# A change to a kernel

A Trainium2 kernel in Tile for eight cores. Each change is traced through the code before it is run; then its result is given, and at the end why.

## The inputs

From the reference program:

~~~python
D_MODEL = 1024
BATCH = 1
SEQ = 1024
DEPTH = 2
N_META = 16
CONV_CH = 512
CONV_K = 31
ATT_HEADS = 8
HEAD_DIM = 64
ATT_WIDTH = ATT_HEADS * HEAD_DIM
IDX_HEADS = 8
IDX_DIM = 64
TOPK_MAX = 256
Q_BLOCK = 128
ROPE_THETA = 10000.0
AB_SPLIT_WIDTHS = (CONV_CH, CONV_CH, ATT_WIDTH, ATT_WIDTH, ATT_WIDTH, IDX_HEADS * IDX_DIM, IDX_DIM, IDX_HEADS)
RNN_WIDTH = 1280
RNN_BLOCKS = 10
RNN_BLOCK_W = RNN_WIDTH // RNN_BLOCKS
RNN_CONV_K = 4
RG_C = 8.0
N_GROUPS = 4
EXPERTS_PER_GROUP = 8
N_EXPERTS = N_GROUPS * EXPERTS_PER_GROUP
TOP_K_INNER = 2
D_EXPERT = 512
EXPERT_BLOCK = 128
LN_EPS = 1e-5
DN_ALPHA = (2 * DEPTH) ** 0.25
DN_BETA = (8 * DEPTH) ** -0.25
N_EVEN = (DEPTH + 1) // 2
N_ODD = DEPTH // 2
kernel_name = 'hybrid_conv_dsa_rglru_hmoe'
~~~

The reference program's inputs, by name, type and shape, before any split over the cores:

~~~text
x: bfloat16 [1, 1024, 1024]
meta_tokens: bfloat16 [16, 1024]
ab_w_in: bfloat16 [1, 1024, 3144]
ab_conv_w: bfloat16 [1, 31, 512]
ab_conv_b: bfloat16 [1, 512]
ab_ln_g: bfloat16 [1, 512]
ab_ln_b: bfloat16 [1, 512]
ab_w_out: bfloat16 [1, 1024, 1024]
c_w_in: bfloat16 [1, 1024, 2560]
c_conv_w: bfloat16 [1, 4, 1280]
c_conv_b: bfloat16 [1, 1280]
c_gate_a_w: bfloat16 [1, 10, 128, 128]
c_gate_a_b: bfloat16 [1, 1280]
c_gate_x_w: bfloat16 [1, 10, 128, 128]
c_gate_x_b: bfloat16 [1, 1280]
c_lambda: bfloat16 [1, 1280]
c_w_out: bfloat16 [1, 1280, 1024]
moe_router_group_w: bfloat16 [2, 1024, 4]
moe_router_group_b: bfloat16 [2, 4]
moe_router_expert_w: bfloat16 [2, 1024, 32]
moe_router_expert_b: bfloat16 [2, 32]
moe_w_gate: bfloat16 [2, 32, 1024, 512]
moe_w_up: bfloat16 [2, 32, 1024, 512]
moe_w_down: bfloat16 [2, 32, 512, 1024]
ln_mix_g: bfloat16 [2, 1024]
ln_mix_b: bfloat16 [2, 1024]
ln_ffn_g: bfloat16 [2, 1024]
ln_ffn_b: bfloat16 [2, 1024]
~~~

## The kernel

This version passes the check below. Parts that the changes do not touch are left out, as marked.

~~~python
import numpy as np
import concourse.bass as bass
from concourse import mybir
from concourse.kernels.custom_comms.mesh import tile_mesh_allgather_device, tile_mesh_alltoall_device
BF = mybir.dt.bfloat16
F = mybir.dt.float32
I32 = mybir.dt.int32
ALU = mybir.AluOpType
ACT = mybir.ActivationFunctionType
AX = mybir.AxisListType
RG = [list(range(8))]
ALPHA = float(4.0 ** 0.25)
NEG = -1.0e30
ES = 12288
def input_shard_spec():
    return {"x": (None, ("core_a", "core_b", "hbm"), None)}
def _consts():
    import ml_dtypes
    p = np.arange(128)
    ident = np.eye(128, dtype=np.float32)
    sw = np.where(p % 64 < 32, p + 32, p - 32)
# ... lines 22 to 28 stand in the diff
    small[:, 12] = p
    small[:, 16:25] = np.arange(9)
    small[:, 26:30] = 128.0 * np.arange(4) + 1
    small[:, 32:48] = np.where(np.arange(16)[None] <= (p % 16)[:, None], 0.0, NEG)
    small[:, 48:64] = 0.5 ** (1 + np.arange(16))
    inv = (10000.0 ** (-2.0 * np.arange(32, dtype=np.float32) / 64)).astype(np.float32)
    rows = []
    for r in range(8):
        pos = np.concatenate([16 + 128 * r + np.arange(128), np.arange(16)]).astype(np.float32)
        ang = pos[None, :] * inv[p % 32][:, None]
        sg = np.where(p % 64 < 32, -1.0, 1.0)[:, None]
        thr = (128.0 * r + p)[:, None]
        rows.append(np.concatenate([np.cos(ang), np.sin(ang) * sg, thr], axis=1))
    return np.ascontiguousarray(g), np.ascontiguousarray(small), np.ascontiguousarray(np.stack(rows), dtype=np.float32)
def kernel(tc, ins, outs):
    nc = tc.nc
    V, S, G, PE, SY = nc.vector, nc.scalar, nc.gpsimd, nc.tensor, nc.sync
    pid = nc.partition_id()
    gnp, snp, rnp = _consts()
    gtab = nc.inline_tensor(gnp, name="k_gtab")
    stab = nc.inline_tensor(snp, name="k_stab")
    rtab = nc.inline_tensor(rnp, name="k_rtab")
    NIT = 15
    import contextlib
    with contextlib.ExitStack() as top:
# ... lines 54 to 61 stand in the diff
        yds = [nc.dram_tensor("k_yd%d" % l, [1040, 1024], BF) for l in range(2)]
        small = pp.tile([128, 64], F, name="small")
        smallb = pp.tile([128, 32], BF, name="smallb")
        onec = pp.tile([128, 16], F, name="onec")
        eps = pp.tile([128, 1], F, name="eps")
        mhalf = pp.tile([128, 1], F, name="mhalf")
        V.memset(eps[:], 1e-5)
        V.memset(mhalf[:], -0.5)
        wr = pp.tile([128, 2, 8, 36], BF, name="wr")
        brw = pp.tile([128, 2, 36], BF, name="brw")
        pay = pp.tile([128, 1088], BF, name="pay")
        payM = pp.tile([16, 1088], BF, name="payM")
        hT = pp.tile([128, 8, 144], BF, name="hT")
        lg = pp.tile([128, 2, 1024], BF, name="lg")
        def load_w(dst, src):
# ... lines 77 to 108 stand in the diff
            psp = st.enter_context(tc.psum_pool(name="m0p", bufs=2))
            def sct():
                return psp.tile([128, 1536], F, name="sc")
            def mit():
                return psp.tile([128, 512], F, name="mi")
            xo = m0.tile([128, 1024], BF, name="xo")
            xm = m0.tile([16, 1024], BF, name="xm")
            wk = m0.tile([128, 8, 136], BF, name="wk")
# ... lines 117 to 119 left out
            SY.dma_start(out=xo[:], in_=ins["x"][0])
            SY.dma_start(out=wk[:, :, 64:136], in_=w_in[:, :, 3072:3144])
            S.dma_start(out=cst[:], in_=gtab[:, :])
            S.dma_start(out=xm[:], in_=ins["meta_tokens"][:, :])
            S.dma_start(out=rt[:], in_=rtab[bass.ds(pid, 1)].rearrange("o p n -> p (o n)"))
            S.dma_start(out=cwr[0:31, :], in_=ins["ab_conv_w"][0])
            for i, nm in enumerate(("ab_conv_b", "ab_ln_g", "ab_ln_b")):
                S.dma_start(out=cwr[31 + i:32 + i, :], in_=ins[nm][0:1, :])
            offs = (1536, 2048, 2560, 1024, 0, 512)
            for c in range(4):
                load_w(wq[:, c], w_in[:, :, offs[c]:offs[c] + 512])
            io1152 = Wbig[:, 22224:24304].bitcast(F)
            G.iota(io1152, pattern=[[1, 1040]], base=0, channel_multiplier=0, allow_small_or_imprecise_dtypes=True)
            G.iota(io16[:], pattern=[[1, 640]], base=1, channel_multiplier=0, allow_small_or_imprecise_dtypes=True)
# ... lines 134 to 146 left out
            cat = m0.tile([128, 8, 144], BF, name="cat")
            xT = hT
            tp = mit()[:].bitcast(BF).rearrange("p (a b) -> p a b", a=8)
# ... lines 150 to 152 left out
            tp = mit()[:].bitcast(BF).rearrange("p (a b) -> p a b", a=8)
# ... lines 154 to 163 left out
            cvf = m0.tile([128, 4, 3], F, name="cvf")
# ... lines 165 to 273 left out
            acc = m0.tile([128, 1040], F, name="acc")
# ... lines 275 to 286 left out
            for half in range(2):
                pg, pa = mit(), mit()
# ... lines 289 to 306 left out
            sq = m0.tile([128, 4, 174], F, name="sq")
# ... lines 308 to 310 left out
            for i in range(2):
                pc = mit()
# ... lines 313 to 393 left out
            def smax(ps):
# ... lines 395 to 397 left out
                sm = wp.tile([128, 1], F, name="sm")
# ... lines 399 to 401 left out
            def pvo(h, ps, pb, sm):
                pT = wp.tile([128, 9, 128], BF, name="pT")
                tpa = mit()[:].bitcast(BF).rearrange("p (a b) -> p a b", a=8)
                for j in range(8):
                    PE.transpose(tpa[:, j], pb[:, j * 128:(j + 1) * 128], identb)
                tpb = ps[:, 1152:1216].bitcast(BF)
                PE.transpose(tpb[0:16, :], pb[:, 1024:1040], identb)
                V.tensor_copy(pT[:, 0:6], tpa[:, 0:6])
                S.copy(pT[:, 6:8], tpa[:, 6:8])
                S.copy(pT[0:16, 8], tpb[0:16, :])
                po = ps[:, 1280:1344]
                for j in range(8):
                    PE.matmul(po, lhsT=pT[:, j], rhs=KVa[:, j, 640 + h * 64:640 + (h + 1) * 64], start=(j == 0), stop=False)
                PE.matmul(po, lhsT=pT[0:16, 8], rhs=vm[:, h * 64:(h + 1) * 64], start=False, stop=True)
                V.tensor_scalar(out=oown[:, h * 64:(h + 1) * 64], in0=po, scalar1=sm[:], scalar2=None, op0=ALU.mult)
            cur = qk(0)
            for h in range(8):
                pb, sm = smax(cur)
                nxt_ = qk(h + 1) if h < 7 else None
                pvo(h, cur, pb, sm)
                if h == 0:
                    conv_mean()
                if h == 3:
                    conv_out()
                cur = nxt_
            tpa = mit()[:].bitcast(BF).rearrange("p (a b) -> p a b", a=8)
            for j in range(4):
                PE.transpose(tpa[:, j], oown[:, j * 128:(j + 1) * 128], identb)
# ... lines 430 to 449 stand in the diff
                    PE.transpose(tp[:, k, 0:16], srcM[:, k * 128:(k + 1) * 128], identb[0:16, 0:16])
                V.tensor_copy(hT[:, :, 128:144], tp[:, :, 0:16])
        def route(wp, psp, l, rows, c0, Gout):
            n = "%d" % rows
            pl = psp.tile([128, 36], F, name="pl")
            for k in range(8):
                PE.matmul(pl[0:rows, :], lhsT=hT[:, k, c0:c0 + rows], rhs=wr[:, l, k, :], start=(k == 0), stop=(k == 7))
            L = wp.tile([rows, 36], F, name="L" + n)
            V.tensor_tensor(out=L[:], in0=pl[0:rows, :], in1=brw[0:rows, l], op=ALU.add)
            mx = wp.tile([rows, 1], F, name="mx" + n)
            V.tensor_reduce(out=mx[:], in_=L[:, 0:4], axis=AX.X, op=ALU.max)
            tg = wp.tile([rows, 4], F, name="tg" + n)
            V.tensor_scalar(out=tg[:], in0=L[:, 0:4], scalar1=mx[:], scalar2=None, op0=ALU.subtract)
            eg = wp.tile([rows, 4], F, name="eg" + n)
            gp = wp.tile([rows, 1], F, name="gp" + n)
            S.activation(out=eg[:], in_=tg[:], func=ACT.Exp, accum_out=gp[:])
            tg2 = wp.tile([rows, 4], F, name="tg2" + n)
            V.tensor_scalar(out=tg2[:], in0=tg[:], scalar1=0.0, scalar2=NEG, op0=ALU.is_lt, op1=ALU.mult)
            el = wp.tile([rows, 4, 8], F, name="el" + n)
            V.tensor_tensor(out=el[:], in0=L[:, 4:36].rearrange("p (a b) -> p a b", a=4), in1=tg2[:].unsqueeze(2).to_broadcast([rows, 4, 8]), op=ALU.add)
            m8 = wp.tile([rows, 8], F, name="m8" + n)
            elf = el[:].rearrange("p a b -> p (a b)")
            V.max(m8[:], elf)
            dd = wp.tile([rows, 1], F, name="dd" + n)
            V.tensor_tensor(out=dd[:], in0=m8[:, 0:1], in1=m8[:, 1:2], op=ALU.subtract)
            gg = wp.tile([rows, 3], F, name="gg" + n)
            S.activation(out=gg[:, 0:1], in_=dd[:], func=ACT.Tanh, scale=0.5)
# ... lines 477 to 479 left out
            V.scalar_tensor_tensor(out=gg[:, 2:3], in0=gp[:], scalar=2.0, in1=gg[:, 1:2], op0=ALU.mult, op1=ALU.subtract)
            t1 = wp.tile([rows, 32], F, name="rt1" + n)
            t2 = wp.tile([rows, 32], F, name="rt2" + n)
# ... lines 483 to 485 left out
            V.tensor_copy(Gout[:, 0:32], t1[:])
            V.tensor_tensor(out=Gout[:, 32:64], in0=t1[:], in1=Gout[:, 0:32], op=ALU.subtract)
        def allgather(out, in_, pattern):
            with tc.collective(replica_groups=RG, shared_outs=[out], sems=1) as cc:
                (recv,) = cc.sems
                inc = cc.remote_dma_broadcast_einops(out, in_, remote_sem=recv, repeat=pattern)
                cc.wait_inc(recv, 16, acquire=[out])
        def moe(l, nxt):
# ... lines 494 to 499 stand in the diff
                wp = st.enter_context(tc.sbuf_pool(name="moew%d" % l, bufs=1))
                OH = mp.tile([128, 9, 640], BF, name="OH", offset=0)
                xg = mp.tile([128, 5, 1024], BF, name="xg", offset=11520)
                XT = mp.tile([128, 5, 8, 128], BF, name="XT", offset=21760)
                yb = mp.tile([128, 5, 1024], BF, name="yb", offset=32768)
                RC = mp.tile([128, 8, 1024], BF, name="RC", offset=0)
                RM = mp.tile([16, 8, 1024], BF, name="RM", offset=16384)
                Gall = wp.tile([128, 9, 64], BF, name="Gall")
# ... lines 508 to 514 left out
                G.tensor_copy(aux[:, :, 0:1], smallb[:, 12:13].unsqueeze(1).to_broadcast([128, 9, 1]))
                G.tensor_copy(aux[:, :, 1:2], smallb[:, 16:25].unsqueeze(2))
                if meta:
                    G.memset(Gall[:, 8, :], 0.0)
                with tc.psum_pool(name="r%d" % l, bufs=1) as psp:
                    allgather(hd[0:1024, :].rearrange("(r p) f -> p r f", p=128), pay[:, 0:1024], "R p f -> S p R f")
                    make_hT(psp, pay[:, 0:1024], None)
                    route(wp, psp, l, 128, 0, pay[:, 1024:1088])
                    tile_mesh_allgather_device(tc, Gall[:, 0:8, :], pay[:, 1024:1088], "R p f -> S p R f", replica_groups=RG)
                    if meta:
# ... lines 525 to 579 left out
                    V.tensor_tensor(out=sb_[:, :, 0:nt], in0=pos[:, :, 0:nt], in1=small[:, 26:30].unsqueeze(2).to_broadcast([128, 4, nt]), op=ALU.add)
# ... lines 581 to 583 left out
                    V.tensor_reduce(out=sid[:, 0:nt], in_=sa[:, :, 0:nt].rearrange("p e t -> p t e"), axis=AX.X, op=ALU.add)
                    for t in range(nt):
                        V.tensor_scalar(out=OH[:, t], in0=io16[:], scalar1=sid[:, t:t + 1], scalar2=None, op0=ALU.is_equal)
                    def slots(wx, pt, nb, n):
                        tq = wx.tile([128, nb, 5], F, name="tq" + n)
                        V.tensor_copy(tq[:], pt[:])
                        tok = wx.tile([128, nb], F, name="tok" + n)
                        V.scalar_tensor_tensor(out=tok[:], in0=tq[:, :, 1], scalar=128.0, in1=tq[:, :, 0], op0=ALU.mult, op1=ALU.add)
                        ti = wx.tile([128, nb], I32, name="ti" + n)
                        V.tensor_copy(ti[:], tok[:])
                        gate = wx.tile([128, nb], F, name="gate" + n)
                        V.tensor_tensor(out=gate[:], in0=tq[:, :, 2], in1=tq[:, :, 3], op=ALU.add)
                        ts = wx.tile([128, nb], F, name="ts" + n)
                        V.tensor_scalar(out=ts[:], in0=tq[:, :, 4], scalar1=-4096.0, scalar2=4096.0, op0=ALU.mult, op1=ALU.add)
                        si = wx.tile([128, nb], I32, name="si" + n)
# ... lines 599 to 607 stand in the diff
                def scatter(src, si, b):
                    G.indirect_dma_start(out=yd[:, :], out_offset=bass.IndirectOffsetOnAxis(ap=si[:, b:b + 1].bitcast(mybir.dt.uint32), axis=0), in_=src, in_offset=None,
                                         bounds_check=1039, oob_is_err=False)
                def transp(psp, src, dst):
                    tp = psp.tile([128, 8, 128], BF, name="tpx")
                    for k in range(8):
# ... lines 614 to 630 stand in the diff
                            PE.matmul(py[:, c * 512:(c + 1) * 512], lhsT=hb[:, i], rhs=Wbig[:, bass.ds(ebase + 8192 + i * 1024 + c * 512, 512)], start=(i == 0), stop=(i == 3))
# ... lines 632 to 639 stand in the diff
                            V.tensor_scalar(out=ict[:], in0=ict[:], scalar1=1.0, scalar2=None, op0=ALU.add)
                            px2, qx2, exi2 = extra_sel(wx)
                            V.scalar_tensor_tensor(out=px2[:, :, 0:nt], in0=px2[:, :, 0:nt], scalar=1.0, in1=qx2[:, :, 0:nt], op0=ALU.add, op1=ALU.mult)
                            sid2 = wx.tile([128, 9], F, name="sid2")
                            V.tensor_reduce(out=sid2[:, 0:nt], in_=px2[:, :, 0:nt].rearrange("p e t -> p t e"), axis=AX.X, op=ALU.add)
                            for t in range(nt):
                                V.tensor_scalar(out=OH[:, t, 0:128], in0=io16[:, 0:128], scalar1=sid2[:, t:t + 1], scalar2=None, op0=ALU.is_equal)
                            pt2 = psp.tile([128, 1, 5], F, name="pt2")
                            for t in range(nt):
                                PE.matmul(pt2[:, 0], lhsT=OH[:, t, 0:128], rhs=aux[:, t, :], start=(t == 0), stop=(t == nt - 1))
                            ti2, gate2, si2 = slots(wx, pt2, 1, "x")
                            lxg = yb[:, 0]
# ... lines 652 to 808 stand in the diff
~~~

## The check

Each version is built for the chip and then run in the instruction-level simulator with its race detector on. The run must end, and the outputs must be finite and agree with the reference within bounds. A version can fail by a data race, a semaphore race, a deadlock, NaN or inf, wrong values, a read of memory that it has not written, or a refusal by the build. The simulator fills memory that was never written with NaN and refuses most reads of bytes that still belong to an earlier tile. Tile gives a tile its slot at its first write; tiles of one tag take their slots in the order in which the code first writes them, while other ready work may be reordered; a deadlock over slots is found when the kernel is built.

## Change 1, to the kernel above

~~~diff
--- before.py
+++ after.py
@@ -22,7 +22,8 @@
     perm = np.zeros((128, 128), np.float32)
     perm[sw, p] = 1
     U = (p[:, None] < p[None, :]).astype(np.float32)
-    g = np.concatenate([ident, perm, U], axis=1).astype(ml_dtypes.bfloat16)
+    hi = np.float32(np.float32(ALPHA).astype(ml_dtypes.bfloat16))
+    g = np.concatenate([ident, perm, U, ident * hi, ident * (np.float32(ALPHA) - hi)], axis=1).astype(ml_dtypes.bfloat16)
     small = np.zeros((128, 64), np.float32)
     small[:, 0:8] = 128.0 * np.arange(1, 9)
     small[:, 8:12] = np.arange(4)
@@ -54,8 +55,9 @@
         pp = top.enter_context(tc.sbuf_pool(name="persist", bufs=1))
         Wbig = pp.tile([128, 4 * ES], BF, name="Wbig")
         Wo = pp.tile([128, 10240], BF, name="Wo")
-        cst = pp.tile([128, 384], BF, name="cst")
+        cst = pp.tile([128, 640], BF, name="cst")
         identb, permb, Ub = cst[:, 0:128], cst[:, 128:256], cst[:, 256:384]
+        aIs = (cst[:, 384:512], cst[:, 512:640])
         onesb = pp.tile([128, 128], BF, name="onesb")
         io16 = pp.tile([128, 640], mybir.dt.float16, name="io16")
         hds = [nc.dram_tensor("k_hd%d" % l, [1040, 1024], BF) for l in range(2)]
@@ -77,32 +79,45 @@
             SY.dma_start(out=dst, in_=src)
         wq = Wbig[:, 2 * ES:4 * ES].rearrange("p (c k n) -> p c k n", c=6, k=8)
         w_in = ins["ab_w_in"][0].rearrange("(k p) n -> p k n", p=128)
-        def expert_dma(l, j):
+        def expert_dma(l, j, parts=(0, 1, 2)):
             base = j * ES
-            for i, nm in enumerate(("moe_w_gate", "moe_w_up")):
-                load_w(Wbig[:, base + i * 4096: base + (i + 1) * 4096].rearrange("p (k n) -> p k n", k=8),
-                       ins[nm][l, bass.ds(pid + 8 * j, 1)].rearrange("o (k p) n -> p (o k) n", p=128))
-            load_w(Wbig[:, base + 8192: base + 12288].rearrange("p (k n) -> p k n", k=4),
-                   ins["moe_w_down"][l, bass.ds(pid + 8 * j, 1)].rearrange("o (k p) n -> p (o k) n", p=128))
+            for i in parts:
+                load_w(Wbig[:, base + i * 4096: base + (i + 1) * 4096].rearrange("p (k n) -> p k n", k=(8, 8, 4)[i]),
+                       ins[("moe_w_gate", "moe_w_up", "moe_w_down")[i]][l, bass.ds(pid + 8 * j, 1)].rearrange("o (k p) n -> p (o k) n", p=128))
         def load_ln(gn, bn, l):
             SY.dma_start(out=lg[:, 0], in_=ins[gn][l].partition_broadcast(128))
             SY.dma_start(out=lg[:, 1], in_=ins[bn][l].partition_broadcast(128))
-        def ln_rows(wp, rows, res, ps, hb, y=None):
-            n = "%d" % rows
+        def residual(ps, rows, res):
+            for c in range(2):
+                for i in range(2):
+                    PE.matmul(ps[0:rows, c * 512:(c + 1) * 512], lhsT=aIs[i][0:rows, 0:rows], rhs=res[:, c * 512:(c + 1) * 512], start=(i == 0), stop=False)
+        def ln_rows(wp, ps, hb, y=None):
             if y is None:
-                y = wp.tile([rows, 1024], F, name="y" + n)
-            y_ = y[:, :]
-            V.scalar_tensor_tensor(out=y_, in0=res, scalar=ALPHA, in1=ps, op0=ALU.mult, op1=ALU.add)
-            bs = wp.tile([rows, 2, 6], F, name="bs" + n)
+                y = wp.tile([128, 1024], F, name="y128")[:]
+            bs = wp.tile([128, 2, 6], F, name="bs128")
             for i in range(2):
-                V.bn_stats(bs[:, i], y_[:, i * 512:(i + 1) * 512])
-            mv = wp.tile([rows, 2], F, name="mv" + n)
+                V.bn_stats(bs[:, i], ps[:, i * 512:(i + 1) * 512])
+            mv = wp.tile([128, 2], F, name="mv128")
             V.bn_aggr(mv[:], bs[:].rearrange("p a b -> p (a b)"))
-            rsd = wp.tile([rows, 1], F, name="rsd" + n)
-            G.tensor_tensor(out=rsd[:], in0=mv[:, 1:2], in1=eps[0:rows], op=ALU.add)
-            G.tensor_tensor(out=rsd[:], in0=rsd[:], in1=mhalf[0:rows], op=ALU.pow)
-            V.scalar_tensor_tensor(out=y_, in0=y_, scalar=mv[:, 0:1], in1=lg[0:rows, 0], op0=ALU.subtract, op1=ALU.mult)
-            V.scalar_tensor_tensor(out=hb, in0=y_, scalar=rsd[:], in1=lg[0:rows, 1], op0=ALU.mult, op1=ALU.add)
+            rsd = wp.tile([128, 1], F, name="rsd128")
+            G.tensor_tensor(out=rsd[:], in0=mv[:, 1:2], in1=eps[:], op=ALU.add)
+            G.tensor_tensor(out=rsd[:], in0=rsd[:], in1=mhalf[:], op=ALU.pow)
+            V.scalar_tensor_tensor(out=y, in0=ps[:, 0:1024], scalar=mv[:, 0:1], in1=lg[:, 0], op0=ALU.subtract, op1=ALU.mult)
+            for i in range(2):
+                V.scalar_tensor_tensor(out=hb[:, i * 512:(i + 1) * 512], in0=y[:, i * 512:(i + 1) * 512], scalar=rsd[:], in1=lg[:, 1, i * 512:(i + 1) * 512], op0=ALU.mult, op1=ALU.add)
+        def ln_meta(wp, ps, hb, y):
+            q = wp.tile([16, 4], F, name="lnm")
+            S.activation(out=y, in_=ps, func=ACT.Identity, accum_out=q[:, 0:1])
+            G.tensor_scalar(out=q[:, 1:2], in0=q[:, 0:1], scalar1=-1.0 / 1024, scalar2=None, op0=ALU.mult)
+            S.activation(out=hb, in_=y, func=ACT.Square, bias=q[:, 1:2], accum_out=q[:, 2:3])
+            G.tensor_scalar(out=q[:, 2:3], in0=q[:, 2:3], scalar1=1.0 / 1024, scalar2=1e-5, op0=ALU.mult, op1=ALU.add)
+            G.tensor_tensor(out=q[:, 2:3], in0=q[:, 2:3], in1=mhalf[0:16], op=ALU.pow)
+            G.tensor_tensor(out=q[:, 3:4], in0=q[:, 1:2], in1=q[:, 2:3], op=ALU.mult)
+            S.activation(out=y, in_=y, func=ACT.Identity, scale=q[:, 2:3], bias=q[:, 3:4])
+            G.tensor_tensor(out=y, in0=y, in1=lg[0:16, 0], op=ALU.mult)
+            G.tensor_tensor(out=hb, in0=y, in1=lg[0:16, 1], op=ALU.add)
+        def hold(dst, src):
+            G.tensor_copy(dst, src)
         with contextlib.ExitStack() as st:
             m0 = st.enter_context(tc.sbuf_pool(name="m0", bufs=1))
             wp = st.enter_context(tc.sbuf_pool(name="m0w", bufs=2))
@@ -430,20 +445,23 @@
             V.tensor_copy(cat[:, 4:8, 0:128], tpa[:, 0:4])
             wov = Wo[:, 0:8192].rearrange("p (k n) -> p k n", k=8)
             po, pom = sct(), sct()
+            residual(po, 128, xo[:])
             for c in range(2):
                 for k in range(8):
-                    PE.matmul(po[:, c * 512:(c + 1) * 512], lhsT=cat[:, k, 0:128], rhs=wov[:, k, c * 512:(c + 1) * 512], start=(k == 0), stop=(k == 7))
+                    PE.matmul(po[:, c * 512:(c + 1) * 512], lhsT=cat[:, k, 0:128], rhs=wov[:, k, c * 512:(c + 1) * 512], start=False, stop=(k == 7))
+            residual(pom, 16, xm[:])
             for c in range(2):
                 for k in range(8):
-                    PE.matmul(pom[0:16, c * 512:(c + 1) * 512], lhsT=cat[:, k, 128:144], rhs=wov[:, k, c * 512:(c + 1) * 512], start=(k == 0), stop=(k == 7))
-            ln_rows(m0, 128, xo[:], po[:, 0:1024], pay[:, 0:1024], acc[:, 0:1024])
-            ln_rows(m0, 16, xm[:], pom[0:16, 0:1024], payM[:, 0:1024], Wo[0:16, 8192:10240].bitcast(F))
+                    PE.matmul(pom[0:16, c * 512:(c + 1) * 512], lhsT=cat[:, k, 128:144], rhs=wov[:, k, c * 512:(c + 1) * 512], start=False, stop=(k == 7))
+            ln_rows(m0, po, pay[:, 0:1024], acc[:, 0:1024])
+            ln_meta(m0, pom[0:16, 0:1024], payM[:, 0:1024], Wo[0:16, 8192:10240].bitcast(F))
         def make_hT(psp, srcO, srcM):
             if srcO is not None:
                 tp = psp.tile([128, 8, 128], BF, name="tph")
                 for k in range(8):
                     PE.transpose(tp[:, k], srcO[:, k * 128:(k + 1) * 128], identb)
-                V.tensor_copy(hT[:, :, 0:128], tp[:])
+                V.tensor_copy(hT[:, 0:4, 0:128], tp[:, 0:4])
+                S.copy(hT[:, 4:8, 0:128], tp[:, 4:8])
             if srcM is not None:
                 tp = psp.tile([128, 8, 128], BF, name="tph")
                 for k in range(8):
@@ -494,6 +512,7 @@
             nt = 9 if l == 0 else 8
             meta = l == 0
             hd = hds[l]
+            order = (4, 2, 3, 0, 1) if l == 0 else (0, 1, 2, 3, 4)
             yd = yds[l]
             with contextlib.ExitStack() as st:
                 mp = st.enter_context(tc.sbuf_pool(name="moe%d" % l, bufs=1))
@@ -599,9 +618,12 @@
                         V.tensor_tensor(out=si[:], in0=ts[:], in1=tok[:], op=ALU.add)
                         return ti, gate, si
                     pt = psp.tile([128, 5, 5], F, name="pt")
-                    for b in (4, 2, 3, 0, 1):
+                    for b in order:
                         for t in range(nt):
                             PE.matmul(pt[:, b], lhsT=OH[:, t, b * 128:(b + 1) * 128], rhs=aux[:, t, :], start=(t == 0), stop=(t == nt - 1))
+                    wu = psp.tile([128, 512], F, name="wu")
+                    for _ in range(8):
+                        PE.matmul(wu[:], lhsT=identb, rhs=OH[:, 0, 0:512], start=True, stop=True)
                     ti, gate, si = slots(wp, pt, 5, "")
                 def gather(dst, ti, b):
                     G.indirect_dma_start(out=dst, out_offset=None, in_=hd[:, :], in_offset=bass.IndirectOffsetOnAxis(ap=ti[:, b:b + 1].bitcast(mybir.dt.uint32), axis=0))
@@ -614,17 +636,19 @@
                         PE.transpose(tp[:, k], src[:, k * 128:(k + 1) * 128], identb)
                     V.tensor_copy(dst[:, 0:4], tp[:, 0:4])
                     S.copy(dst[:, 4:8], tp[:, 4:8])
-                def ffn(wx, psp, xt, ebase, gcol, yout):
-                    pg = psp.tile([128, 4, 128], F, name="pg")
-                    pu = psp.tile([128, 4, 128], F, name="pu")
-                    for o, ps in ((0, pg), (4096, pu)):
-                        for f in range(4):
-                            for k in range(8):
-                                PE.matmul(ps[:, f], lhsT=Wbig[:, bass.ds(ebase + o + k * 512 + f * 128, 128)], rhs=xt[:, k], start=(k == 0), stop=(k == 7))
+                def ffn_in(psp, xt, ebase, o, nm):
+                    ps = psp.tile([128, 4, 128], F, name=nm)
+                    for f in range(4):
+                        for k in range(8):
+                            PE.matmul(ps[:, f], lhsT=Wbig[:, bass.ds(ebase + o + k * 512 + f * 128, 128)], rhs=xt[:, k], start=(k == 0), stop=(k == 7))
+                    return ps
+                def ffn_act(wx, pg, pu):
                     sg = wx.tile([128, 4, 128], F, name="sg")
                     S.activation(out=sg[:], in_=pg[:], func=ACT.Silu)
                     hb = wx.tile([128, 4, 128], BF, name="hb")
                     V.tensor_tensor(out=hb[:], in0=sg[:], in1=pu[:], op=ALU.mult)
+                    return hb
+                def ffn_out(psp, hb, ebase, gcol, yout):
                     py = psp.tile([128, 1024], F, name="py", bufs=1)
                     for c in range(2):
                         for i in range(4):
@@ -632,8 +656,9 @@
                     S.activation(out=yout[:, 0:512], in_=py[:, 0:512], func=ACT.Copy, scale=gcol)
                     V.tensor_scalar(out=yout[:, 512:1024], in0=py[:, 512:1024], scalar1=gcol, scalar2=None, op0=ALU.mult)
                 nreg = nc.values_load(nxi[0:1, 0:1], min_val=0, max_val=32)
-                for b in (4, 2, 3, 0, 1):
+                for b in order:
                     gather(xg[:, b], ti, b)
+                nxt("slots", Gall)
                 with tc.If(nreg > 1):
                     with tc.For_i(1, nreg) as _i:
                         with tc.sbuf_pool(name="lw%d" % l, bufs=1) as wx, tc.psum_pool(name="lp%d" % l, bufs=1) as psp:
@@ -652,157 +677,215 @@
                             gather(lxg, ti2, 0)
                             transp(psp, lxg, XT[:, 0])
                             exr2 = PE.value_load(exi2[0:1, 0:1], min_val=0, max_val=3 * ES)
-                            ffn(wx, psp, XT[:, 0], exr2, gate2[:, 0:1], yb[:, 1])
+                            pg2 = ffn_in(psp, XT[:, 0], exr2, 0, "pg")
+                            pu2 = ffn_in(psp, XT[:, 0], exr2, 4096, "pu")
+                            ffn_out(psp, ffn_act(wx, pg2, pu2), exr2, gate2[:, 0:1], yb[:, 1])
                             scatter(yb[:, 1], si2, 0)
                 with tc.sbuf_pool(name="fw%d" % l, bufs=2) as wx, tc.psum_pool(name="f%d" % l, bufs=2) as psp:
                     exr = PE.value_load(exi[0:1, 0:1], min_val=0, max_val=3 * ES)
-                    for b in (4, 2, 3, 0, 1):
-                        transp(psp, xg[:, b], XT[:, b])
-                        ffn(wx, psp, XT[:, b], exr if b == 4 else b * ES, gate[:, b:b + 1], yb[:, b])
+                    eb = [0, ES, 2 * ES, 3 * ES, exr]
+                    transp(psp, xg[:, order[0]], XT[:, order[0]])
+                    pg = ffn_in(psp, XT[:, order[0]], eb[order[0]], 0, "pg")
+                    for i, b in enumerate(order):
+                        nb = order[i + 1] if i < 4 else None
+                        if nb is not None:
+                            transp(psp, xg[:, nb], XT[:, nb])
+                        pu = ffn_in(psp, XT[:, b], eb[b], 4096, "pu")
+                        hb = ffn_act(wx, pg, pu)
+                        if nb is not None:
+                            pg = ffn_in(psp, XT[:, nb], eb[nb], 0, "pg")
+                        ffn_out(psp, hb, eb[b], gate[:, b:b + 1], yb[:, b])
                         scatter(yb[:, b], si, b)
-                        if nxt is not None and b == 3:
-                            nxt[0]()
+                        nxt("block%d" % i, None)
                 load_ln("ln_ffn_g", "ln_ffn_b", l)
-                if meta:
-                    tile_mesh_allgather_device(tc, RM[:], yd[1024:1040, :], "R p f -> S p R f", replica_groups=RG)
-                tile_mesh_alltoall_device(tc, RC[:], yd[0:1024, :].rearrange("(s p) f -> p s f", p=128), "R p S f -> S p R f", replica_groups=RG)
-                if nxt is not None:
-                    nxt[1](RC)
                 with tc.sbuf_pool(name="l%d" % l, bufs=1) as wx, tc.psum_pool(name="lnp%d" % l, bufs=1) as psp:
+                    tile_mesh_alltoall_device(tc, RC[:], yd[0:1024, :].rearrange("(s p) f -> p s f", p=128), "R p S f -> S p R f", replica_groups=RG)
+                    if meta:
+                        tile_mesh_allgather_device(tc, RM[:], yd[1024:1040, :], "R p f -> S p R f", replica_groups=RG)
+                    nxt("sums", RC)
                     po = psp.tile([128, 1024], F, name="po")
+                    residual(po, 128, pay[:, 0:1024])
+                    if meta:
+                        pom = psp.tile([128, 1024], F, name="pom")
+                        residual(pom, 16, payM[:, 0:1024])
                     for c in range(2):
                         for r in range(8):
-                            PE.matmul(po[:, c * 512:(c + 1) * 512], lhsT=identb, rhs=RC[:, r, c * 512:(c + 1) * 512], start=(r == 0), stop=(r == 7))
+                            PE.matmul(po[:, c * 512:(c + 1) * 512], lhsT=identb, rhs=RC[:, r, c * 512:(c + 1) * 512], start=False, stop=(r == 7))
+                    ln_rows(wx, po, pay[:, 0:1024])
                     if meta:
-                        pom = psp.tile([128, 1024], F, name="pom")
                         for c in range(2):
                             for r in range(8):
-                                PE.matmul(pom[0:16, c * 512:(c + 1) * 512], lhsT=identb[0:16, 0:16], rhs=RM[:, r, c * 512:(c + 1) * 512], start=(r == 0), stop=(r == 7))
-                    ln_rows(wx, 128, pay[:, 0:1024], po[:], pay[:, 0:1024])
-                    if meta:
-                        ln_rows(wx, 16, payM[:, 0:1024], pom[0:16, :], payM[:, 0:1024])
+                                PE.matmul(pom[0:16, c * 512:(c + 1) * 512], lhsT=identb[0:16, 0:16], rhs=RM[:, r, c * 512:(c + 1) * 512], start=False, stop=(r == 7))
+                        ym = wx.tile([16, 1024], F, name="y16")
+                        ln_meta(wx, pom[0:16, :], payM[:, 0:1024], ym[:])
         wcin = ins["c_w_in"][0].rearrange("(k p) n -> p k n", p=128)
         cv = Wbig[:, 2 * ES:2 * ES + 20480].rearrange("p (c k n) -> p c k n", c=5, k=8)
-        def load_c1():
-            for c in (2, 3, 4):
+        mA = top.enter_context(tc.sbuf_pool(name="mA", bufs=1))
+        wg2 = mA.tile([128, 2, 10, 128], BF, name="wg2")
+        d1 = mA.tile([128, 10, 4, 128], BF, name="d1")
+        cvr = mA.tile([5, 1280], BF, name="cvr")
+        brow = mA.tile([1, 3, 1280], BF, name="brow")
+        onr = mA.tile([1, 160], BF, name="onr")
+        cvf = mA.tile([128, 10, 5], F, name="cvf1")
+        hla = mA.tile([128, 10], F, name="hla")
+        lb = mA.tile([128, 10], F, name="lb")
+        qrt = mA.tile([128, 1], F, name="qrt")
+        def prep1():
+            SY.dma_start(out=cvr[0:4, :], in_=ins["c_conv_w"][0])
+            SY.dma_start(out=cvr[4:5, :], in_=ins["c_lambda"][0:1, :])
+            for i, nm in enumerate(("c_conv_b", "c_gate_a_b", "c_gate_x_b")):
+                SY.dma_start(out=brow[:, i], in_=ins[nm][0:1, :])
+            G.memset(onr[:], 1.0)
+            G.memset(qrt[:], 0.25)
+            with tc.psum_pool(name="pr1", bufs=1) as psp:
+                tp = psp.tile([128, 10, 8], BF, name="tpc")
+                for n in range(10):
+                    PE.transpose(tp[:, n, 0:5], cvr[:, n * 128:(n + 1) * 128], identb[0:5, 0:5])
+                V.tensor_copy(cvf[:], tp[:, :, 0:5])
+            lam = cvf[:, :, 4]
+            S.activation(out=hla[:], in_=lam, func=ACT.Abs)
+            S.activation(out=hla[:], in_=hla[:], func=ACT.Exp, scale=-1.0)
+            S.activation(out=hla[:], in_=hla[:], func=ACT.Ln, bias=onec[:, 0:1])
+            V.tensor_scalar(out=lb[:], in0=lam, scalar1=-1.0, scalar2=0.0, op0=ALU.mult, op1=ALU.max)
+            V.tensor_tensor(out=hla[:], in0=hla[:], in1=lb[:], op=ALU.add)
+            V.tensor_scalar(out=hla[:], in0=hla[:], scalar1=-4.0, scalar2=None, op0=ALU.mult)
+        def load_c(cs):
+            for c in cs:
                 load_w(cv[:, c], wcin[:, :, c * 512:(c + 1) * 512])
-        def load_c2(RC):
-            G.tensor_copy(cv[0:1, 0, 0, 0:1], RC[0:1, 0, 0:1])
-            for c in (0, 1):
-                load_w(cv[:, c], wcin[:, :, c * 512:(c + 1) * 512])
-            load_w(Wo[:].rearrange("p (k n) -> p k n", k=10), ins["c_w_out"][0].rearrange("(k p) n -> p k n", p=128))
-            expert_dma(1, 0)
-            expert_dma(1, 1)
-        moe(0, (load_c1, load_c2))
+        def after0(stage, t):
+            if stage == "slots":
+                prep1()
+            elif stage == "block0":
+                SY.dma_start(out=wg2[:, 0], in_=ins["c_gate_a_w"][0].rearrange("n c d -> c n d"))
+                SY.dma_start(out=wg2[:, 1], in_=ins["c_gate_x_w"][0].rearrange("n c d -> c n d"))
+            elif stage == "block2":
+                load_c((2, 3, 4))
+            elif stage == "sums":
+                hold(cv[0:1, 0:2, 0, 0:1], t[0:1, 0, 0:2].unsqueeze(2))
+                load_c((0, 1))
+            if stage.startswith("block"):
+                i = int(stage[5:])
+                for n in (2 * i, 2 * i + 1):
+                    for k in range(4):
+                        if k % 2:
+                            V.tensor_scalar(out=d1[:, n, k], in0=identb, scalar1=cvf[:, n, k:k + 1], scalar2=None, op0=ALU.mult)
+                        else:
+                            S.activation(out=d1[:, n, k], in_=identb, func=ACT.Copy, scale=cvf[:, n, k:k + 1])
+        moe(0, after0)
+        def expert_held(j, parts, src):
+            base = j * ES
+            for i in parts:
+                hold(Wbig[0:1, base + i * 4096:base + i * 4096 + 1], src)
+            expert_dma(1, j, parts)
         with contextlib.ExitStack() as st:
             m1 = st.enter_context(tc.sbuf_pool(name="m1", bufs=1))
-            cvec = m1.tile([128, 8, 10], BF, name="cvec")
-            wg2 = m1.tile([128, 2, 10, 128], BF, name="wg2")
-            with nc.allow_non_contiguous_dma(reason="small"):
-                for k in range(4):
-                    S.dma_start(out=cvec[:, k], in_=ins["c_conv_w"][0, k].rearrange("(t c) -> c t", c=128))
-                for i, nm in enumerate(("c_conv_b", "c_gate_a_b", "c_gate_x_b", "c_lambda")):
-                    S.dma_start(out=cvec[:, 4 + i], in_=ins[nm][0].rearrange("(t c) -> c t", c=128))
-            SY.dma_start(out=wg2[:, 0], in_=ins["c_gate_a_w"][0].rearrange("n c d -> c n d"))
-            SY.dma_start(out=wg2[:, 1], in_=ins["c_gate_x_w"][0].rearrange("n c d -> c n d"))
-            cvf = m1.tile([128, 8, 10], F, name="cvf1")
-            V.tensor_copy(cvf[:], cvec[:])
-            la = m1.tile([128, 10], F, name="la")
-            lb = m1.tile([128, 10], F, name="lb")
-            S.activation(out=la[:], in_=cvf[:, 7], func=ACT.Abs)
-            S.activation(out=la[:], in_=la[:], func=ACT.Exp, scale=-1.0)
-            S.activation(out=la[:], in_=la[:], func=ACT.Ln, bias=onec[:, 0:1])
-            V.tensor_scalar(out=lb[:], in0=cvf[:, 7], scalar1=-1.0, scalar2=0.0, op0=ALU.mult, op1=ALU.max)
-            V.tensor_tensor(out=la[:], in0=la[:], in1=lb[:], op=ALU.add)
-            V.tensor_scalar(out=la[:], in0=la[:], scalar1=-8.0, scalar2=None, op0=ALU.mult)
+            NX = 147
             xr = m1.tile([128, 10, 150], BF, name="xr")
+            gx = m1.tile([128, 10, 128], F, name="gx")
             gt = m1.tile([128, 10, 128], BF, name="gt")
             xh = m1.tile([128, 9, 30], BF, name="xh")
             xe = m1.tile([128, 10, 3], BF, name="xe")
-            V.memset(xr[:, :, 131:134], 0.0)
+            G.memset(xr[:, :, 131:134], 0.0)
             with tc.psum_pool(name="q1", bufs=2) as psp:
                 make_hT(psp, pay[:, 0:1024], payM[:, 0:1024])
-                def cproj(t):
-                    ps = psp.tile([128, 144], F, name="ps")
-                    col = t * 128
-                    for k in range(8):
-                        PE.matmul(ps[:], lhsT=cv[:, col // 512, k, col % 512:col % 512 + 128], rhs=hT[:, k, :], start=(k == 0), stop=(k == 7))
-                    return ps
-                for n in range(10):
-                    ps = cproj(10 + n)
-                    V.tensor_copy(xr[:, n, 3:131], ps[:, 0:128])
-                    V.tensor_copy(xr[:, n, 134:150], ps[:, 128:144])
-                V.tensor_copy(xe[:], xr[:, :, 128:131])
+                for n0, n1 in ((0, 3), (3, 6), (6, 8), (8, 10)):
+                    ps = psp.tile([128, 3, 144], F, name="ps")
+                    for n in range(n0, n1):
+                        col = (10 + n) * 128
+                        for k in range(8):
+                            PE.matmul(ps[:, n - n0], lhsT=cv[:, col // 512, k, col % 512:col % 512 + 128], rhs=hT[:, k, :], start=(k == 0), stop=(k == 7))
+                    V.tensor_copy(xr[:, n0:n1, 3:131], ps[:, 0:n1 - n0, 0:128])
+                    S.copy(xr[:, n0:n1, 134:150], ps[:, 0:n1 - n0, 128:144])
+                G.tensor_copy(xe[:], xr[:, :, 128:131])
                 tile_mesh_allgather_device(tc, xh[:, 1:9, :], xe[:].rearrange("p a b -> p (a b)"), "R p f -> S p R f", replica_groups=RG)
-                V.tensor_copy(xh[:, 0, :].rearrange("p (a b) -> p a b", a=10), xr[:, :, 147:150])
-                for n in range(10):
-                    ps = cproj(n)
-                    S.activation(out=gt[:, n], in_=ps[:, 0:128], func=ACT.Gelu_apprx_tanh)
-                V.tensor_copy(xr[:, :, 0:3], xh[:, bass.ds(pid, 1), :].rearrange("p o (a b) -> p (o a) b", a=10))
-            expert_dma(1, 2)
-            expert_dma(1, 3)
-            NX = 147
+                G.tensor_copy(xh[:, 0, :].rearrange("p (a b) -> p a b", a=10), xr[:, :, 147:150])
+                for n0, n1 in ((0, 4), (4, 8), (8, 10)):
+                    ps = psp.tile([128, 4, 128], F, name="pgt")
+                    for n in range(n0, n1):
+                        col = n * 128
+                        for k in range(8):
+                            PE.matmul(ps[:, n - n0], lhsT=cv[:, col // 512, k, col % 512:col % 512 + 128], rhs=hT[:, k, 0:128], start=(k == 0), stop=(k == 7))
+                    V.tensor_copy(gx[:, n0:n1], ps[:, 0:n1 - n0])
+                G.tensor_copy(xr[:, :, 0:3], xh[:, bass.ds(pid, 1), :].rearrange("p o (a b) -> p (o a) b", a=10))
+            hold(Wo[0:1, 0:1], xr[0:1, 0, 0:1])
+            load_w(Wo[:].rearrange("p (k n) -> p k n", k=10), ins["c_w_out"][0].rearrange("(k p) n -> p k n", p=128))
+            expert_held(0, (0, 1), xr[0:1, 0, 0:1])
+            load_ln("ln_mix_g", "ln_mix_b", 1)
             xc = m1.tile([128, 10, NX], BF, name="xc")
+            tr = m1.tile([128, 10, NX], F, name="tr")
             av = m1.tile([128, 10, NX], F, name="av")
             uv = m1.tile([128, 10, NX], F, name="uv")
+            sq = m1.tile([128, 10, NX], F, name="sq")
+            hs = m1.tile([128, 10, NX], F, name="hs")
+            ce = m1.tile([128, 2, 10], F, name="ce")
+            a0 = m1.tile([128, 10], F, name="a0")
             with tc.psum_pool(name="q2", bufs=2) as psp, tc.sbuf_pool(name="q2s", bufs=2) as wp:
-                for n in range(10):
-                    d = wp.tile([128, 4, 128], BF, name="d1")
-                    for k in range(4):
-                        V.tensor_scalar(out=d[:, k], in0=identb, scalar1=cvf[:, k, n:n + 1], scalar2=None, op0=ALU.mult)
-                    pc = psp.tile([128, NX], F, name="pc")
-                    for k in range(4):
-                        PE.matmul(pc[:], lhsT=d[:, k], rhs=xr[:, n, k:k + NX], start=(k == 0), stop=(k == 3))
-                    S.activation(out=xc[:, n], in_=pc[:], func=ACT.Identity, bias=cvf[:, 4, n:n + 1])
-                    pr = psp.tile([128, NX], F, name="pr")
-                    PE.matmul(pr[:], lhsT=wg2[:, 0, n], rhs=xc[:, n], start=True, stop=True)
-                    pi = psp.tile([128, NX], F, name="pi")
-                    PE.matmul(pi[:], lhsT=wg2[:, 1, n], rhs=xc[:, n], start=True, stop=True)
-                    S.activation(out=av[:, n], in_=pr[:], func=ACT.Sigmoid, bias=cvf[:, 5, n:n + 1])
-                    ii = wp.tile([128, NX], F, name="ii")
-                    S.activation(out=ii[:], in_=pi[:], func=ACT.Sigmoid, bias=cvf[:, 6, n:n + 1])
-                    V.tensor_tensor(out=uv[:, n], in0=ii[:], in1=xc[:, n], op=ALU.mult)
-                for n in range(10):
-                    S.activation(out=av[:, n], in_=av[:, n], func=ACT.Exp, scale=la[:, n:n + 1])
-                sq = m1.tile([128, 10, NX], F, name="sq")
-                V.tensor_tensor(out=sq[:], in0=av[:], in1=av[:], op=ALU.mult)
-                S.activation(out=sq[:], in_=sq[:], func=ACT.Sqrt, scale=-1.0, bias=onec[:, 0:1])
+                for n0, n1 in ((0, 3), (3, 6), (6, 8), (8, 10)):
+                    m = n1 - n0
+                    pc = psp.tile([128, 3, NX], F, name="pc")
+                    pr = psp.tile([128, 3, NX], F, name="pr")
+                    pi = psp.tile([128, 3, NX], F, name="pi")
+                    for n in range(n0, n1):
+                        for k in range(4):
+                            PE.matmul(pc[:, n - n0], lhsT=d1[:, n, k], rhs=xr[:, n, k:k + NX], start=(k == 0), stop=False)
+                        PE.matmul(pc[:, n - n0], lhsT=brow[0:1, 0, n * 128:(n + 1) * 128], rhs=onr[0:1, 0:NX], start=False, stop=True)
+                    V.tensor_copy(xc[:, n0:n1], pc[:, 0:m])
+                    for i, ps in ((0, pr), (1, pi)):
+                        for n in range(n0, n1):
+                            PE.matmul(ps[:, n - n0], lhsT=wg2[:, i, n], rhs=xc[:, n], start=True, stop=False)
+                            PE.matmul(ps[:, n - n0], lhsT=brow[0:1, 1 + i, n * 128:(n + 1) * 128], rhs=onr[0:1, 0:NX], start=False, stop=True)
+                    S.activation(out=tr[:, n0:n1], in_=pr[:, 0:m], func=ACT.Tanh, scale=0.5)
+                    ti = wp.tile([128, 3, NX], F, name="ti")
+                    S.activation(out=ti[:, 0:m], in_=pi[:, 0:m], func=ACT.Tanh, scale=0.5)
+                    for n in range(n0, n1):
+                        S.activation(out=av[:, n], in_=tr[:, n], func=ACT.Exp, scale=hla[:, n:n + 1], bias=hla[:, n:n + 1])
+                    V.scalar_tensor_tensor(out=uv[:, n0:n1], in0=ti[:, 0:m], scalar=1.0, in1=xc[:, n0:n1], op0=ALU.add, op1=ALU.mult)
+                    G.tensor_tensor(out=sq[:, n0:n1], in0=av[:, n0:n1], in1=av[:, n0:n1], op=ALU.mult)
+                sm = m1.tile([128, 10], F, name="sm")
+                V.tensor_reduce(out=sm[:], in_=tr[:, :, 0:128], axis=AX.X, op=ALU.add)
+                V.scalar_tensor_tensor(out=sm[:], in0=sm[:], scalar=128.0, in1=hla[:], op0=ALU.add, op1=ALU.mult)
+                S.activation(out=ce[:, 0], in_=sm[:], func=ACT.Exp)
+                S.activation(out=sq[:], in_=sq[:], func=ACT.Sqrt, scale=-0.25, bias=qrt[:])
+                V.tensor_copy(a0[:].unsqueeze(2), av[:, :, 0:1])
+                V.memset(av[:, :, 0:1], 0.0)
+                V.memset(av[:, :, 131:132], 0.0)
                 V.tensor_tensor(out=uv[:], in0=uv[:], in1=sq[:], op=ALU.mult)
-                hl = m1.tile([128, 10, 128], F, name="hl")
-                apr = m1.tile([128, 10, 128], F, name="apr")
-                hm = m1.tile([128, 10, 16], F, name="hm")
-                zer = m1.tile([128, 128], F, name="zer")
-                V.memset(zer[:], 0.0)
-                for n in range(10):
-                    V.tensor_tensor_scan(out=hl[:, n], data0=av[:, n, 0:128], data1=uv[:, n, 0:128], initial=0.0, op0=ALU.mult, op1=ALU.add)
-                    V.tensor_tensor_scan(out=apr[:, n], data0=av[:, n, 0:128], data1=zer[:], initial=1.0, op0=ALU.mult, op1=ALU.add)
-                    V.tensor_tensor_scan(out=hm[:, n], data0=av[:, n, 131:147], data1=uv[:, n, 131:147], initial=0.0, op0=ALU.mult, op1=ALU.add)
-                ce = m1.tile([128, 2, 10], F, name="ce")
-                V.tensor_copy(ce[:, 0], apr[:, :, 127])
-                V.tensor_copy(ce[:, 1], hl[:, :, 127])
+                V.tensor_tensor_scan(out=hs[:].rearrange("p a b -> p (a b)"), data0=av[:].rearrange("p a b -> p (a b)"), data1=uv[:].rearrange("p a b -> p (a b)"), initial=0.0, op0=ALU.mult, op1=ALU.add)
+                V.tensor_copy(ce[:, 1].unsqueeze(2), hs[:, :, 127:128])
                 cea = m1.tile([128, 8, 20], F, name="cea")
                 tile_mesh_allgather_device(tc, cea[:], ce[:].rearrange("p a b -> p (a b)"), "R p f -> S p R f", replica_groups=RG)
-                cr = m1.tile([128, 8, 10], F, name="cr")
-                V.tensor_copy(cr[:, 0], hm[:, :, 15])
-                for s in range(7):
-                    V.tensor_tensor(out=cr[:, s + 1], in0=cea[:, s, 0:10], in1=cr[:, s], op=ALU.mult)
-                    V.tensor_tensor(out=cr[:, s + 1], in0=cr[:, s + 1], in1=cea[:, s, 10:20], op=ALU.add)
-                myc = m1.tile([128, 10], F, name="myc")
-                V.tensor_copy(myc[:].unsqueeze(1), cr[:, bass.ds(pid, 1), :])
+                S.activation(out=gt[:], in_=gx[:], func=ACT.Gelu_apprx_tanh)
+                ca = m1.tile([128, 10, 9], F, name="ca")
+                cb = m1.tile([128, 10, 9], F, name="cb")
+                cc_ = m1.tile([128, 10, 9], F, name="cc_")
+                V.memset(ca[:, :, 0:1], 0.0)
+                V.tensor_copy(cb[:, :, 0:1], hs[:, :, 146:147])
+                V.tensor_copy(ca[:, :, 1:9], cea[:, :, 0:10].rearrange("p s n -> p n s"))
+                V.tensor_copy(cb[:, :, 1:9], cea[:, :, 10:20].rearrange("p s n -> p n s"))
+                V.tensor_tensor_scan(out=cc_[:].rearrange("p a b -> p (a b)"), data0=ca[:].rearrange("p a b -> p (a b)"), data1=cb[:].rearrange("p a b -> p (a b)"), initial=0.0, op0=ALU.mult, op1=ALU.add)
+                V.tensor_tensor(out=a0[:].unsqueeze(2), in0=a0[:].unsqueeze(2), in1=cc_[:, :, bass.ds(pid, 1)], op=ALU.mult)
+                V.tensor_tensor(out=uv[:, :, 0:1], in0=uv[:, :, 0:1], in1=a0[:].unsqueeze(2), op=ALU.add)
                 yT = m1.tile([128, 10, 128], BF, name="yT")
-                for n in range(10):
-                    V.scalar_tensor_tensor(out=hl[:, n], in0=apr[:, n], scalar=myc[:, n:n + 1], in1=hl[:, n], op0=ALU.mult, op1=ALU.add)
-                    V.tensor_tensor(out=yT[:, n], in0=hl[:, n], in1=gt[:, n], op=ALU.mult)
-            load_ln("ln_mix_g", "ln_mix_b", 1)
+                for n0 in (0, 5):
+                    V.tensor_tensor_scan(out=hs[:, n0:n0 + 5].rearrange("p a b -> p (a b)"), data0=av[:, n0:n0 + 5].rearrange("p a b -> p (a b)"), data1=uv[:, n0:n0 + 5].rearrange("p a b -> p (a b)"), initial=0.0, op0=ALU.mult, op1=ALU.add)
+                    (G if n0 == 0 else V).tensor_tensor(out=yT[:, n0:n0 + 5], in0=hs[:, n0:n0 + 5, 0:128], in1=gt[:, n0:n0 + 5], op=ALU.mult)
+            expert_held(0, (2,), cea[0:1, 0, 0:1])
+            expert_held(1, (0, 1, 2), cea[0:1, 0, 0:1])
+            expert_held(2, (0, 1, 2), cea[0:1, 0, 0:1])
             wov = Wo[:].rearrange("p (k n) -> p k n", k=10)
-            with tc.sbuf_pool(name="wo1", bufs=1) as wp, tc.psum_pool(name="wop1", bufs=1) as psp:
+            with tc.psum_pool(name="wop1", bufs=1) as psp:
                 po = psp.tile([128, 1024], F, name="po")
-                for c in range(2):
-                    for k in range(10):
-                        PE.matmul(po[:, c * 512:(c + 1) * 512], lhsT=yT[:, k], rhs=wov[:, k, c * 512:(c + 1) * 512], start=(k == 0), stop=(k == 9))
-                ln_rows(wp, 128, pay[:, 0:1024], po[:], pay[:, 0:1024])
-        moe(1, None)
+                residual(po, 128, pay[:, 0:1024])
+                for k in range(10):
+                    for c in range(2):
+                        PE.matmul(po[:, c * 512:(c + 1) * 512], lhsT=yT[:, k], rhs=wov[:, k, c * 512:(c + 1) * 512], start=False, stop=(k == 9))
+                ln_rows(m1, po, pay[:, 0:1024])
+        def after1(stage, t):
+            if stage == "slots":
+                expert_held(3, (0, 1, 2), t[0:1, 0, 0:1])
+        moe(1, after1)
         with tc.sbuf_pool(name="fin", bufs=1) as wp:
-            FIN = wp.tile([128, 8, 1024], BF, name="FIN")
-            tile_mesh_allgather_device(tc, FIN[:], pay[:, 0:1024], "R p f -> S p R f", replica_groups=RG)
-            SY.dma_start(out=outs[0][0].rearrange("(r p) f -> p r f", p=128), in_=FIN[:])
+            for c in range(2):
+                FIN = wp.tile([128, 8, 512], BF, name="FIN%d" % c)
+                tile_mesh_allgather_device(tc, FIN[:], pay[:, c * 512:(c + 1) * 512], "R p f -> S p R f", replica_groups=RG)
+                (SY, S)[c].dma_start(out=outs[0][0].rearrange("(r p) f -> p r f", p=128)[:, :, c * 512:(c + 1) * 512], in_=FIN[:])
~~~

### Trace

1. The diff, in order.
- `_consts`: `g` grows from 384 to 640 columns (two scaled identities); `cst` grows to match; `aIs` names columns 384:640.
- `expert_dma` gains `parts`. `residual` is new. `ln_rows` reads PSUM directly. `ln_meta` (ScalarE and GpSimd) and `hold` are new.
- End of mixer 0: `po`, `pom` are seeded by `residual`; the later matmuls lose `start=True`.
- `make_hT`: its evacuation is split between VectorE and ScalarE.
- `moe`: `order`, a PSUM tag `wu`, the `ffn` split in three and pipelined, callbacks `nxt(stage, t)`, collectives moved inside pool `l%d`.
- New pool `mA` in `top`, with `prep1`, `load_c`, `after0`, `expert_held`.
- Mixer 1 is rewritten: pool `m1`, PSUM `q1`/`q2`/`wop1`, segmented scans.
- The final gather is in two halves, `FIN0` and `FIN1`.

2. Residual. For `c=0`: `aIs[0]` with start true, `aIs[1]` with start false, then the eight or ten products with start false. `c=0` covers 512 fp32, one 2 KiB bank, and `c=1` the next. Does the second start clear the first sum's bits? The Trainium skill's PSUM page says that `first_mm` clears only the bank it writes, on the quadrants it writes. The two `c` ranges are different banks, so both seeds survive. In the 16-row case `lhsT` is `[0:16, 0:16]` and `rhs` has 16 rows, so K and M agree. ALPHA is split into a bf16 high part and a remainder, so precision holds.

3. `ln_rows`. `bn_stats` reads 512 columns of `ps` twice. The next instruction takes `in0=ps[:, 0:1024]` from PSUM and `lg` from SBUF, so there is one PSUM tensor input. `y` is fp32 in SBUF; in mixer 0 it is `acc[:, 0:1024]`. The output is (x - mean)·gain·rstd + bias, as before.

4. `ln_meta`. ScalarE reads `pom` and sums into `q[:,0]`; GpSimd scales by -1/1024; `Square` with that bias sums into `q[:,2]`. Then come /1024, +1e-5, pow -0.5, and bias = -mean·rstd. GpSimd touches only `q`, `y`, `lg`, `hb`, all SBUF. `Wo[0:16, 8192:10240].bitcast(F)` has 1024 fp32. Closed.

5. FFN pipeline. Pool `f%d` holds `tpx`, `pg`, `pu` at two slots of one bank each, six, and `py` with `bufs=1` at two banks: eight in all. First trip: `pg` slot 0, then `pu` slot 0, then next `pg` slot 1. Middle trip: the third `pg` takes slot 0, whose reader, the first Silu, is already written earlier. Last trip: `nb` is None and no `pg` is made. No slot cycle.

6. Weights overwritten early? At "block2" for layer 0, `order[2]` is 3. `cv[:, 2:5]` is `Wbig` 32768 to 45056, parts of experts 2 and 3, whose matmuls (blocks 1 and 2) were emitted already. The dynamic block, `exr`, was block 0. "sums" fills 24576 to 32768, in expert 2. All go through `Wbig` accesses that Tile orders.

7. Layer-1 constants. "slots" runs `prep1`, which writes `cvf`, `hla`, `brow`, `onr`, `qrt`. "block0" to "block4" write `d1` for n = 0,1 up to 8,9. All ten are covered before mixer 1.

8. Recurrence. a = exp(hla·(tanh+1)) with hla = -4·softplus gives exp(-8·softplus·sigmoid). `sq` = sqrt(0.25 - 0.25a²) supplies the half missing from (tanh+1)·xc. Zeros in `av` at columns 0 and 131 restart the flat scan of 1470 elements at each row and at the meta part. `a0` keeps the first factor; `ce[:,0]` is the product of 128 factors; the carry enters `uv[:, :, 0:1]`. The meta end is column 146. The values are right.

9. Mixer 1 PSUM. `pc` is 3·147·4 = 1764 bytes; `ps` 1728; `pgt` 2048. Each group closes before the next start in the bank. `q1`: `tph`, `ps`, `pgt` at two slots make six banks; `q2` also six. Closed. For `wu`, the bank count of pool `r%d` depends on left-out lines.

10. Space: `mA` now lives beside both later phases. Persist in bytes per partition: `Wbig` 98304, `Wo` 20480, `cst` 1280, `onesb` 256, `io16` 1280, `small` 256, `smallb` 64, `onec` 64, `eps`+`mhalf` 8, `wr` 1152, `brw` 144, `pay`+`payM` 4352, `hT` 2304, `lg` 4096. Sum 134040, without padding.
`mA`: `wg2` 5120, `d1` 10240, `cvr` 2560, `brow` 7680, `onr` 320, `cvf1` 200, `hla`+`lb` 80, `qrt` 4. Sum 26204. Together 160244. The skill's SBUF page gives 224 KiB less 16 KiB of descriptor scratch, about 208 KiB, so about 52,600 remain.

11. Does mixer 1 fit in about 52,600? `m1`: `xr` 3000, `gx` 5120, `gt` 2560, `xh` 540, `xe` 60, `xc` 2940, five fp32 tiles of 5880 (`tr`, `av`, `uv`, `sq`, `hs`) 29400, `ce` 80, `a0` 40, `sm` 40, `cea` 640, `ca`/`cb`/`cc_` 1080, `yT` 2560, and from `ln_rows(m1, ...)` `y128` 4096 with 60 of statistics. Running: 8120, 10680, 11280, 14220, 43620, 43780, 44420, 45500, 48060, 52216. Nested `q2s` holds `ti` at 1764 bytes, two slots: 3528. Sum 55744, which is about 3,150 bytes over.

12. Could `q2s` share the end of `m1`? `y128` is first written after `q2s` closes, but it belongs to pool `m1`, opened earlier and still open. How an open pool takes its range is not stated by the skill, so a second place is needed that does not depend on it.

13. Layer-0 MoE, pool `l0`. `mp` ends with `yb` at 32768 + 10240 = 43008. `l0` holds `y128` 4096, `bs128` 48, `mv128` 8, `rsd128` 4, `y16` 4096, `lnm` 16: 8268. Total 160244 + 43008 + 8268 = 211520, leaving about 1,300 for `moew0`, which is open throughout. Printed tiles there: `Gall` 1152; `route` at 128 rows `L` 144, `mx` 4, `tg` 16, `eg` 16, `gp` 4, `tg2` 16, `el` 128, `m8` 32, `dd` 4, `gg` 12, `rt1` and `rt2` 256, sum 632; `slots` 100 + 5·20 = 200. That is 1984, at least 512 over before padding, and the left-out tiles only add. Without the 26204 bytes of `mA` the same sum would fit easily.

14. Final gather: `FIN0` and `FIN1` are 8192 bytes each, after the other pools close. No issue.

15. Weighing. Data flow, PSUM groups and arithmetic close. What remains is space: `mA` is held through mixer 1 and both MoE layers, and two independent sums exceed about 208 KiB, by at least 512 and by about 3 KB. The margin is small and rests on the usable size being 208 KiB, so some doubt stays. The forecast is a refusal at the build for lack of SBUF space.

Verdict before the run: the build refuses it (chance of passing: 40 in 100).

### Result

The version was refused by the build.

~~~text
ValueError: Not enough space for pool "fw0" with 6 kb per partition, max_allocated=0 in MemoryType.SB. There was 4.375 kb per partition left
Pool allocated at kernel.py:774
~~~

## Trying a fix

Steps 11 and 13 name the shortage but not this pool. `fw0` holds `sg` (2048 bytes) and `hb` (1024) at `bufs=2`, 6 kb; 4.375 kb is left, 1664 bytes short. The new pool `mA` takes about 26 kb. Its `cvr`, 2560 bytes, is used only inside `prep1`, which ends before `fw0` opens, so a pool scoped there releases enough. `brow` and `d1` are needed later. The two shortages of those steps need curing too. `l0` asks 8192 bytes for `y128` and `y16`, while `yb` is idle after the scatters. `m1` plus `q2s` exceeds the space by about 3,600 bytes with 32-byte padding, while `sq` is dead before the last `ln_rows`. Both work rows can lie in those tiles.

~~~diff
--- before.py
+++ after.py
@@ -712,11 +712,10 @@
                         for r in range(8):
                             PE.matmul(po[:, c * 512:(c + 1) * 512], lhsT=identb, rhs=RC[:, r, c * 512:(c + 1) * 512], start=False, stop=(r == 7))
-                    ln_rows(wx, po, pay[:, 0:1024])
+                    ln_rows(wx, po, pay[:, 0:1024], yb[:, 0:2].rearrange("p a b -> p (a b)").bitcast(F))
                     if meta:
                         for c in range(2):
                             for r in range(8):
                                 PE.matmul(pom[0:16, c * 512:(c + 1) * 512], lhsT=identb[0:16, 0:16], rhs=RM[:, r, c * 512:(c + 1) * 512], start=False, stop=(r == 7))
-                        ym = wx.tile([16, 1024], F, name="y16")
-                        ln_meta(wx, pom[0:16, :], payM[:, 0:1024], ym[:])
+                        ln_meta(wx, pom[0:16, :], payM[:, 0:1024], yb[0:16, 2:4].rearrange("p a b -> p (a b)").bitcast(F))
         wcin = ins["c_w_in"][0].rearrange("(k p) n -> p k n", p=128)
         cv = Wbig[:, 2 * ES:2 * ES + 20480].rearrange("p (c k n) -> p c k n", c=5, k=8)
@@ -724,5 +723,4 @@
         wg2 = mA.tile([128, 2, 10, 128], BF, name="wg2")
         d1 = mA.tile([128, 10, 4, 128], BF, name="d1")
-        cvr = mA.tile([5, 1280], BF, name="cvr")
         brow = mA.tile([1, 3, 1280], BF, name="brow")
         onr = mA.tile([1, 160], BF, name="onr")
@@ -732,11 +730,12 @@
         qrt = mA.tile([128, 1], F, name="qrt")
         def prep1():
-            SY.dma_start(out=cvr[0:4, :], in_=ins["c_conv_w"][0])
-            SY.dma_start(out=cvr[4:5, :], in_=ins["c_lambda"][0:1, :])
             for i, nm in enumerate(("c_conv_b", "c_gate_a_b", "c_gate_x_b")):
                 SY.dma_start(out=brow[:, i], in_=ins[nm][0:1, :])
             G.memset(onr[:], 1.0)
             G.memset(qrt[:], 0.25)
-            with tc.psum_pool(name="pr1", bufs=1) as psp:
+            with tc.sbuf_pool(name="pr1s", bufs=1) as sp, tc.psum_pool(name="pr1", bufs=1) as psp:
+                cvr = sp.tile([5, 1280], BF, name="cvr")
+                SY.dma_start(out=cvr[0:4, :], in_=ins["c_conv_w"][0])
+                SY.dma_start(out=cvr[4:5, :], in_=ins["c_lambda"][0:1, :])
                 tp = psp.tile([128, 10, 8], BF, name="tpc")
                 for n in range(10):
@@ -880,5 +879,5 @@
                     for c in range(2):
                         PE.matmul(po[:, c * 512:(c + 1) * 512], lhsT=yT[:, k], rhs=wov[:, k, c * 512:(c + 1) * 512], start=False, stop=(k == 9))
-                ln_rows(m1, po, pay[:, 0:1024])
+                ln_rows(m1, po, pay[:, 0:1024], sq[:].rearrange("p a b -> p (a b)")[:, 0:1024])
         def after1(stage, t):
             if stage == "slots":
~~~

At `fw0` 4480 + 2560 = 7040 bytes are left for 6144. `l0` keeps only statistics, about 160 bytes. `m1` falls to 48384 bytes and `q2s` adds 3584, against about 52576. The reused tiles carry ordinary dependencies, and each work row is written in full before it is read. The risks are a left-out allocation, the bitcast of a rearranged slice, and a fault in the rewritten mixer or its collectives that the build has not yet reached. Chance of passing: 73 in 100.

The patched version passed the check.

The run confirms that every pool now fits; it was not on a chip. The patch cures the fault and keeps the change. It gives up separate bytes: tiles placed later over `cvr`'s must wait for `prep1`'s reads. The forecast's "against about 52576" is outdated: with `cvr` gone about 55136 are free. No run tested a hunk alone. `brow` is another place: 7680 bytes per partition for one partition's rows.

## Why change 1 failed

A tile's bytes are reserved on all 128 partitions, a rule of the allocator, so the five-row `cvr` costs its full row length everywhere for as long as its pool is open. The kernel before the change opened the same `fw%d` tiles without `mA`. Its `wg2` sat in `m1`, which opened only after layer 0, so no tile of mixer 1 took space there.

On a chip. The build refuses this version, so no program exists and nothing reaches a chip.

The trace in hindsight. The forecast was right. Steps 10 and 13 decided it: `mA` held beside `moe0` and `moew0`. Recounted, 134040, 26204, 211520, the excess of at least 512 and step 11's of about 3,150 all hold. Step 13 charged pool `l0`; `fw0` opens earlier and fails first, and step 5 looked only at the PSUM pool opened beside it.

Step 14 is false: "after the other pools close"; `mA` and `persist` are still open in `top`, though the space suffices. Three slips change nothing. In step 3 the instruction that takes `in0=ps[:, 0:1024]` is the next to read `ps`, but `bn_aggr` and two GpSimd instructions stand between. Step 4's list of what GpSimd touches leaves out `mhalf`, which is also in SBUF. Step 15's two sums are not independent, since both contain the same 160244 bytes.

Step 13 counted only the printed tiles of `moew0`; the message puts that pool at about 4,900 bytes with padding, against 1984 printed before padding. Step 12's doubt stays open: the refused build stopped before it reached `m1`. In the patched version the sum through `m1` and `q2s` is 209332 before padding, which fits whether or not `q2s` can share.

To carry over. When a change moves tiles into a pool that stays open across earlier phases, add it to every pool opened inside those phases, first opened first. Count a tile's full free size on every partition, even if it uses one or five.
